# A change to a kernel

A Trainium2 kernel in Tile. Each change is traced through the code before it is run; then its result is given, and at the end why.

## The inputs

From the reference program:

~~~python
D_MODEL = 1024
BATCH = 1
SEQ = 512
DEPTH = 2
DEC_BATCH = 1
DEC_SEQ = 32
PAST_LEN = 256
CHUNK = 64
N_META = 16
N_MIXERS = 2
N_GLA_LAYERS = (DEPTH + 1) // 2
N_MLA_LAYERS = DEPTH // 2
D_FF = 2816
RMS_EPS = 1e-6
GLA_HEADS = 4
GLA_KEY_DIM = D_MODEL // 2
GLA_VALUE_DIM = D_MODEL
GLA_DK = GLA_KEY_DIM // GLA_HEADS
GLA_DV = GLA_VALUE_DIM // GLA_HEADS
GLA_GATE_RANK = 16
GLA_GATE_NORMALIZER = 16.0
GLA_BLOCK = CHUNK
GLA_IN_DIM = 2 * GLA_KEY_DIM + 2 * GLA_VALUE_DIM + GLA_GATE_RANK
MLA_HEADS = 8
MLA_Q_RANK = 384
MLA_KV_RANK = 256
MLA_NOPE = 128
MLA_ROPE = 64
MLA_V = 128
MLA_DOWN_DIM = MLA_Q_RANK + MLA_KV_RANK + MLA_ROPE
ROPE_THETA = 10000.0
Q_BLOCK = 128
kernel_name = "hybrid_gla_mla_macaron_stream_step"
~~~

The reference program's inputs, by name, type and shape:

~~~text
x_prompt: float32 [1, 512, 1024]
x_sample: float32 [1, 32, 1024]
state_gla: float32 [1, 1, 4, 128, 256]
cache_mla_latent: float32 [1, 1, 256, 256]
cache_mla_rope: float32 [1, 1, 256, 64]
meta_tokens: float32 [16, 1024]
ffn1_norm: float32 [2, 1024]
ffn1_w_gate: float32 [2, 1024, 2816]
ffn1_w_up: float32 [2, 1024, 2816]
ffn1_w_down: float32 [2, 2816, 1024]
mix_norm: float32 [2, 1024]
gla_w_in: float32 [1, 1024, 3088]
gla_w_gate_up: float32 [1, 16, 512]
gla_b_gate: float32 [1, 512]
gla_head_norm: float32 [1, 256]
gla_w_out: float32 [1, 1024, 1024]
mla_w_down: float32 [1, 1024, 704]
mla_q_norm: float32 [1, 384]
mla_w_uq: float32 [1, 384, 1536]
mla_kv_norm: float32 [1, 256]
mla_w_uk: float32 [1, 256, 8, 128]
mla_w_uv: float32 [1, 256, 8, 128]
mla_w_out: float32 [1, 1024, 1024]
ffn2_norm: float32 [2, 1024]
ffn2_w_gate: float32 [2, 1024, 2816]
ffn2_w_up: float32 [2, 1024, 2816]
ffn2_w_down: float32 [2, 2816, 1024]
final_norm: float32 [1024]
~~~

## The kernel

This version passes the check below. Parts that the changes do not touch are left out, as marked.

~~~python
from contextlib import ExitStack
from functools import partial
import numpy as np
import concourse.bass as bass
import concourse.tile as tile
from concourse import mybir
from concourse._compat import with_exitstack
F32 = mybir.dt.float32
F32R = mybir.dt.float32r
I32 = mybir.dt.int32
AF = mybir.ActivationFunctionType
ALU = mybir.AluOpType
AX = mybir.AxisListType
PSUM = bass.MemoryType.PSUM
P = 128
D = 1024
ND = D // P
SEQ, LS, META, PAST, CHUNK = 512, 32, 16, 256, 64
T = SEQ + LS + META
TQ = SEQ + LS
KP = META + SEQ
KPAD = KP + 48
KS = PAST + LS
D_FF = 2816
FT = D_FF // P
GROUPS = ((0, 8), (8, 15), (15, 22))
GH, MH = 4, 8
GATE = 16
EPS = 1e-6
HALF_T = ((0, T // 2), (T // 2, T))
HALF_Q = ((0, TQ // 2), (TQ // 2, TQ))
SCALE = (128 + 64) ** -0.5
NEG = -3.0e38
RSQ_MAGIC = float(0x5F3759DF - 2**22 - 2**30)
NORM_COLS = {}
# ... lines 36 to 40 left out
NCOLS = _c
V_COLS = (256 + GATE, 256, 256, 256)
V_PARTS = ((3, 3, 2), (4, 4), (4, 4), (4, 4))
def weight_plan():
    plan = []
    def ffn(i, l):
        for gi, (f0, f1) in enumerate(GROUPS):
            for f in range(f0, f1):
                plan.append((("g", i, l, f), 8))
                plan.append((("u", i, l, f), 8))
            for m in range(ND):
                plan.append((("d", i, l, gi, m), f1 - f0))
    ffn(1, 0)
    for h in range(GH):
        plan.extend((("v", h, j), nk * V_COLS[h] / P) for j, nk in enumerate(V_PARTS[h]))
        plan.append((("q", h), 8))
        plan.append((("k", h), 8))
# ... lines 58 to 78 left out
PLAN, WSIZE = weight_plan()
class Normed(list):
    def __init__(self, net, name, halves):
        self.net, self.w0, self.halves, self.y = net, NORM_COLS[name], halves, None
        self.squared, self.scaled = [0, 0], [False, False]
    def parts(self, m, hf):
        net, nc = self.net, self.net.nc
        c = slice(*self.halves[hf])
        if not self:
            self.extend((net.xtile(), net.xtile()) for _ in range(ND))
            self.y = net.np_.tile([P, T], F32, name="yn", tag="yn")
        hm, w = net.h[:, m, c], net.nv[:, self.w0 + m:self.w0 + m + 1]
        hi, lo = self[m]
        nc.scalar.activation(hi[:, c], hm, AF.Copy, scale=w)
        nc.vector.scalar_tensor_tensor(lo[:, c], hm, w, hi[:, c].bitcast(F32), op0=ALU.mult, op1=ALU.subtract)
    def square(self, hf):
        c0, c1 = self.halves[hf]
        m = self.squared[hf]
        self.net.square(self.net.h[:, m, c0:c1], c1 - c0, hf, m == 0)
        self.squared[hf] += 1
    def __call__(self, m, hf):
        self.parts(m, hf)
        self.square(hf)
    def scale(self, hf):
        c = slice(*self.halves[hf])
        if not self.scaled[hf]:
            while self.squared[hf] < ND:
                self.square(hf)
            self.net.rsqrt_mean(hf, self.y[:, c], c.stop - c.start, D)
            self.scaled[hf] = True
        return self.y[:, c]
class Net:
    def __init__(self, ctx, tc, a):
        self.tc, self.nc, self.a, self.ctx = tc, tc.nc, a, ctx
        E = lambda **k: ctx.enter_context(tc.tile_pool(**k))
# ... lines 114 to 117 left out
        self.ps = E(name="ps", bufs=4, space=PSUM)
        nc = self.nc
        self.h = self.g.tile([P, ND, T], F32, name="h")
        self.nv = self.g.tile([P, NCOLS], F32, name="nv")
        self.ident = self.g.tile([P, P], F32, name="ident")
        self.ones = self.g.tile([P, P], F32, name="ones")
# ... lines 124 to 126 left out
    def bank(self, tag="ps"):
        return self.ps.tile([P, 512], F32, name=tag, tag=tag, bufs=5 if tag == 's' else 3)
    def xtile(self):
        return self.xp.tile([P, T], F32R, name="x", tag="x")
    def split(self, hi, lo, src):
        self.nc.scalar.copy(hi, src)
        self.nc.vector.tensor_tensor(lo, src, hi.bitcast(F32), op=ALU.subtract)
    def load(self, key, pieces=1):
# ... lines 135 to 137 left out
        raw = self.w.tile([P, 8 * P], F32, name="raw", tag="raw", bufs=2)
        hi = self.w.tile([P, 8, P], F32R, name="whi", tag="whi")
        lo = self.w.tile([P, 8, P], F32R, name="wlo", tag="wlo")
# ... lines 141 to 145 left out
        return hi, lo
    def prefetch(self, *keys):
        for key in keys:
            self.early[key] = self.load(key)
    def mm(self, out, w, b0, xs, cols):
        hi, lo = w
        c = slice(*cols)
        n = len(xs)
        pe = self.nc.tensor
        for k, (xh, xl) in enumerate(xs):
            pe.matmul(out, hi[:, b0 + k, :], xh[:, c], start=k == 0, stop=False)
            pe.matmul(out, lo[:, b0 + k, :], xh[:, c], start=False, stop=False)
        for k, (xh, xl) in enumerate(xs):
            pe.matmul(out, hi[:, b0 + k, :], xl[:, c], start=False, stop=k == n - 1)
    def mm3(self, out, a, b, first, last):
        pe = self.nc.tensor
        pe.matmul(out, a[0], b[0], start=first, stop=False)
        pe.matmul(out, a[1], b[0], start=False, stop=False)
        pe.matmul(out, a[0], b[1], start=False, stop=last)
    def square(self, src, n, half, first):
        nc = self.nc
        if first:
            acc = self.np_.tile([P, 280], F32, name="acc", tag="acc")
            self.accs[half] = acc
            nc.scalar.activation(acc[:, :n], src, AF.Square)
        else:
            acc = self.accs[half]
            sq = self.np_.tile([P, 280], F32, name="sq", tag="sq")
            nc.scalar.activation(sq[:, :n], src, AF.Square)
            nc.vector.tensor_tensor(acc[:, :n], acc[:, :n], sq[:, :n], op=ALU.add)
    def rsqrt_mean(self, half, y, n, dim):
        nc = self.nc
        s = self.bank("s")
        nc.tensor.matmul(s[:, :n], self.ones, self.accs[half][:, :n], start=True, stop=True)
        vh = self.np_.tile([P, 280], F32, name="vh", tag="vh", bufs=1)
        t = self.np_.tile([P, 280], F32, name="t", tag="t", bufs=1)
        self.rsqrt(y, s[:, :n], vh[:, :n], t[:, :n], dim)
    def rsqrt(self, y, s, vh, t, dim):
        v, act = self.nc.vector, self.nc.scalar
        v.tensor_scalar(vh, s, -0.5 / dim, -0.5 * EPS, op0=ALU.mult, op1=ALU.add)
        v.tensor_scalar(y.bitcast(I32), vh.bitcast(I32), -0.5, RSQ_MAGIC, op0=ALU.mult, op1=ALU.add)
        for _ in range(3):
            if y.shape[-1] > 1:
                act.activation(t, y, AF.Square)
            else:
                v.tensor_tensor(t, y, y, op=ALU.mult)
            v.tensor_tensor(t, t, vh, op=ALU.mult)
            v.scalar_tensor_tensor(y, t, 1.5, y, op0=ALU.add, op1=ALU.mult)
    def ffn(self, i, l, xs, halves, after):
        nc = self.nc
        with self.tc.tile_pool(name=f"act{i}{l}", bufs=1) as ap, \
                self.tc.tile_pool(name=f"tmp{i}{l}", bufs=3) as tp:
            for gi, (f0, f1) in enumerate(GROUPS):
                acts = [(ap.tile([P, T], F32R, name=f"ah{j}", tag=f"ah{j}"),
                         ap.tile([P, T], F32R, name=f"al{j}", tag=f"al{j}")) for j in range(f1 - f0)]
# ... lines 201 to 203 left out
                L = {}
                for f, hf in order:
# ... lines 206 to 211 left out
                    G = self.bank()
                    U = self.bank("s")
                    self.mm(G[:, :n], wg, 0, xs, halves[hf])
                    sg = tp.tile([P, 280], F32, name="sg", tag="sg")
# ... lines 216 to 220 left out
                    av = tp.tile([P, 280], F32, name="av", tag="av")
# ... lines 222 to 227 left out
                L = {}
                for m, hf in order:
# ... lines 230 to 234 left out
                    Y = self.bank()
# ... lines 236 to 240 left out
    def gla_constants(self, one):
        nc, a = self.nc, self.a
        mask = one.tile([P, T], F32, name="rmask")
        causal = one.tile([P, P], mybir.dt.uint32, name="causal")
        causs = one.tile([48, 48], mybir.dt.uint32, name="causs")
        wgu = one.tile([GATE, 512], F32, name="wgu")
        for t, name in ((wgu, "wgu"), (mask, "rmask"), (causal, "causal"), (causs, "causs")):
            nc.sync.dma_start(t, a[name])
        aTs = [one.tile([P, P], F32, name=f"aT{j}") for j in range(3)]
        aTq = [one.tile([48, 48], F32, name=f"aTq{j}") for j in range(2)]
        for t in aTs + aTq:
            nc.gpsimd.memset(t, 0.0)
        facs = [one.tile([P, 16], F32, name=f"fac{j}") for j in range(2)]
        for t in facs:
            nc.gpsimd.memset(t, 1.0)
        onec = one.tile([P, 1], F32, name="onec")
        nc.gpsimd.memset(onec, 1.0)
        return mask, causal, causs, wgu, aTs, aTq, facs, onec
    def gla(self, xs, after, one, con):
# ... lines 260 to 263 left out
        with ExitStack() as es:
            E = lambda **k: es.enter_context(tc.tile_pool(**k))
# ... lines 266 to 268 left out
            gd = one.tile([GATE, T], F32, name="gd")
            yt = one.tile([P, 5], F32, name="yt")
            npair = 0
            outs = [None] * GH
            def wout(g):
                order = [(m, hf) for m in range(ND) for hf in (0, 1)]
                if g == 1:
                    order = order[:8] + [(m, 0) for m in range(4, 8)] + [(m, 1) for m in range(4, 8)]
                L = {}
                for m, hf in order:
                    if m // 2 not in L:
                        L[m // 2] = self.load(("go", g, m // 2))
                    c0, c1 = HALF_T[hf]
                    Y = self.bank()
                    self.mm(Y[:, :c1 - c0], L[m // 2], 4 * (m % 2), outs[2 * g] + outs[2 * g + 1], (c0, c1))
                    nc.vector.tensor_tensor(self.h[:, m, c0:c1], Y[:, :c1 - c0], self.h[:, m, c0:c1], op=ALU.add)
                    if g == 1:
                        after(m, hf)
            def values(h):
                nv_ = V_COLS[h]
                wv = [self.load(("v", h, j)) for j in range(len(V_PARTS[h]))]
                if h == 0:
                    xs.scale(0)
                    xs.scale(1)
                ks = []
                for w, nk in zip(wv, V_PARTS[h]):
                    wh, wl = (t.rearrange("p a b -> p (a b)") for t in w)
                    ks.extend((wh[:, k * nv_:(k + 1) * nv_], wl[:, k * nv_:(k + 1) * nv_]) for k in range(nk))
                v = two.tile([P, 5, 256], F32, name="v")
                for i in (0, 1, 2, 3, 4) if h == 0 else (4, 0, 1, 2, 3):
                    c0 = i * P
                    c1 = min(c0 + P, T)
                    m = c1 - c0
                    V = self.bank()
                    out = V[:m, :nv_]
                    for (xh, xl), (wh, wl) in zip(xs, ks):
                        nc.tensor.matmul(out, xh[:, c0:c1], wh, start=wh is ks[0][0], stop=False)
                        nc.tensor.matmul(out, xl[:, c0:c1], wh, start=False, stop=False)
                    for (xh, xl), (wh, wl) in zip(xs, ks):
                        nc.tensor.matmul(out, xh[:, c0:c1], wl, start=False, stop=wl is ks[-1][1])
                    y = yt[:m, i:i + 1]
                    if h == 0:
                        tr = self.bank("s")
                        nc.tensor.transpose(tr[:m, :P], xs.y[:, c0:c1], self.ident)
                        nc.scalar.copy(y, tr[:m, 0:1])
                        gt = two.tile([P, GATE], F32, name="gt")
                        nc.scalar.activation(gt[:m], V[:m, 256:nv_], AF.Copy, scale=y)
                    nc.scalar.activation(v[:m, i, :], V[:m, :256], AF.Copy, scale=y)
                    if h == 0:
                        tr = self.bank("s")
                        nc.tensor.transpose(tr[:GATE, :m], gt[:m], self.ident[:m, :m])
                        nc.scalar.copy(gd[:, c0:c1], tr[:GATE, :m])
                return v
            def queries_keys(h):
                qg = two.tile([P, T], F32, name="qg")
                kg = two.tile([P, T], F32, name="kg")
                wq = self.load(("q", h))
                wk = self.load(("k", h))
                for w, dst, s in ((wq, qg, 128 ** -0.5), (wk, kg, 1.0)):
                    for c0, c1 in HALF_T:
                        Q = self.bank()
                        self.mm(Q[:, :c1 - c0], w, 0, xs, (c0, c1))
                        nc.vector.scalar_tensor_tensor(dst[:, c0:c1], Q[:, :c1 - c0], s, xs.y[:, c0:c1],
                                                       op0=ALU.mult, op1=ALU.mult)
                return qg, kg
            def gates(h):
                ab = one.tile([P, T], F32, name="ab")
                mn = one.tile([P, T], F32, name="mn")
                b = nv[:, bg + h:bg + h + 1]
                for c0, c1 in HALF_T:
                    Z = self.bank()
# ... lines 340 to 348 left out
                E1 = two.tile([P, T], F32, name="E1")
                E2 = mn
                E3 = one.tile([P, T], F32, name="E3")
# ... lines 352 to 364 left out
                elab = two.tile([P, 4, 1], F32, name="elab")
# ... lines 366 to 368 left out
            for h in range(GH):
                state = two.tile([P, 256], F32, name="state")
                nc.scalar.dma_start(state, a["state"][h])
                if h == 0:
                    v = values(h)
                    E1, E2, E3, fac, elab = gates(h)
                    qg, kg = queries_keys(h)
                else:
                    E1, E2, E3, fac, elab = gates(h)
                    qg, kg = queries_keys(h)
                    v = values(h)
                kd = two.tile([P, T], F32, name="kd")
                for c0, c1 in HALF_T:
# ... lines 382 to 385 left out
                qS = one.tile([P, T], F32, name="qS")
                nc.gpsimd.tensor_copy(qS[:, SEQ:TQ], qg[:, SEQ:TQ])
                nc.gpsimd.memset(qS[:, TQ:], 0.0)
                kS = one.tile([P, SEQ], F32, name="kS")
# ... lines 390 to 394 left out
                kts = one.tile([48, P], F32, name="kts")
# ... lines 396 to 398 left out
                kt = two.tile([P, 4, P], F32, name="kt")
# ... lines 400 to 404 left out
                ss = two.tile([P, 16], F32, name="ss")
                def head_norm(i, O, m):
                    junk = one.tile([P, 256], F32, name="junk")
                    nc.scalar.activation(junk[:m], O[:m, :256], AF.Square, accum_out=ss[:m, i:i + 1])
                    y = two.tile([P, 1], F32, name="yo", bufs=4)
                    t1 = two.tile([P, 1], F32, name="t1")
                    t2 = two.tile([P, 1], F32, name="t2")
                    self.rsqrt(y[:m], ss[:m, i:i + 1], t1[:m], t2[:m], 256)
                    o = two.tile([P, 256], F32, name="on", bufs=5)
                    nc.scalar.activation(o[:m], O[:m, :256], AF.Copy, scale=y[:m])
                    on.append(o)
                at = aTq[h % 2]
                A = self.bank("s")
                nc.tensor.matmul(A[:48, :48], kg[:, SEQ:T], qg[:, SEQ:T], start=True, stop=True)
                nc.vector.copy_predicated(at, causs, A[:48, :48])
                O = self.bank("s")
# ... lines 421 to 423 left out
                U = self.bank("s")
                nc.tensor.matmul(U[:, :256], kts[LS:48, :], v[LS:48, 4, :], start=True, stop=True)
                S = two.tile([P, 256], F32, name="S", bufs=3)
                nc.scalar.copy(S, U[:, :256])
                U = self.bank("s")
                nc.tensor.matmul(U[:, :256], kts[:LS, :], v[:LS, 4, :], start=True, stop=True)
                Sn = one.tile([P, 256], F32, name="Sn")
                nc.vector.scalar_tensor_tensor(Sn, state, E1[:, TQ - 1:TQ], U[:, :256], op0=ALU.mult, op1=ALU.add)
                nc.scalar.dma_start(a["o_ss"][h], Sn)
                for p in range(4):
                    c0 = p * P
                    A = self.bank("s")
# ... lines 436 to 442 left out
                    O = self.bank("s")
# ... lines 444 to 446 left out
                    U = self.bank("s")
                    nc.tensor.matmul(U[:, :256], kt[:, p, :], v[:, p, :], start=True, stop=True)
                    S2 = two.tile([P, 256], F32, name="S", bufs=3)
                    nc.vector.scalar_tensor_tensor(S2, S, elab[:, p, :], U[:, :256], op0=ALU.mult, op1=ALU.add)
                    S = S2
                nc.scalar.dma_start(a["o_sp"][h], S)
                r = []
                for m in (2 * h, 2 * h + 1):
                    wr = self.load(("r", m))
                    rt = two.tile([P, T], F32, name="r")
                    for c0, c1 in HALF_T:
                        R = self.bank()
# ... lines 459 to 464 left out
                ot = [(op.tile([P, T], F32R, name="o", tag="o"), op.tile([P, T], F32R, name="o", tag="o")) for _ in range(2)]
                for i0, i1, c0, c1 in ((1, 3, 0, 256), (0, 1, SEQ, T), (3, 5, 256, SEQ)):
                    n = c1 - c0
                    for j in range(2):
                        tr = self.bank("s")
                        for i in range(i0, i1):
                            m = 48 if i == 0 else P
                            nc.tensor.transpose(tr[:, (i - i0) * P:(i - i0) * P + m], on[i][:m, j * P:(j + 1) * P],
                                                self.ident[:m, :m])
                        of = two.tile([P, 256], F32, name="of")
# ... lines 475 to 479 left out
    def temp(self, tag):
        return self.np_.tile([P, 280], F32, name=tag, tag=tag, bufs=1 if tag in ("vh", "t", "y") else 2)
    def rope(self, sw, u, dst, src, n, cols):
        nc = self.nc
        c = slice(*cols)
        for i in range(4):
            j = i ^ 1
            nc.scalar.copy(sw[32 * i:32 * i + 32, :n], src[32 * j:32 * j + 32, :n])
        nc.vector.tensor_tensor(u[:, :n], src[:, :n], self.cos[:, c], op=ALU.mult)
        nc.gpsimd.tensor_tensor(sw[:, :n], sw[:, :n], self.sin[:, c], op=ALU.mult)
        nc.vector.tensor_tensor(dst, u[:, :n], sw[:, :n], op=ALU.add)
    def softmax(self, pool, p, parts):
        nc = self.nc
        st = pool.tile([P, 8], F32, name="st", tag="st", bufs=4)
# ... lines 494 to 506 left out
    def mla_constants(self, one):
        nc, a = self.nc, self.a
        r1 = lambda sh, name: one.tile(sh, F32R, name=name)
# ... lines 510 to 515 left out
        self.cos = one.tile([P, T], F32, name="cos")
        self.sin = one.tile([P, T], F32, name="sin")
        nc.scalar.dma_start(self.cos, a["cos"])
        nc.scalar.dma_start(self.sin, a["sin"])
        with self.tc.tile_pool(name="mlc", bufs=1) as tp:
            latT = tp.tile([P, 2, PAST], F32, name="latT")
            lat = tp.tile([P, 2, 256], F32, name="lat")
            rpT = tp.tile([P, PAST], F32, name="rpT")
            zero = tp.tile([P, 2, 48], F32, name="zero")
# ... lines 525 to 534 left out
    def mla(self, xs, after, one, kp, rp, ks, rs, kt, cq):
# ... lines 536 to 538 left out
        with ExitStack() as es:
            E = lambda **k: es.enter_context(tc.tile_pool(**k))
            two = E(name="ml2", bufs=2)
            with tc.tile_pool(name="mlk", bufs=1) as kp:
                ck = kp.tile([P, 2, T], F32, name="ck")
                cn = kp.tile([P, 2, T], F32, name="cn")
                krf = kp.tile([P, T], F32, name="krf")
                cq = kp.tile([P, 3, TQ], F32, name="cq")
# ... lines 547 to 550 left out
                L = [self.load(("wd", 0)), self.load(("wd", 1))]
                xs.scale(0)
                xs.scale(1)
                for hf, (c0, c1) in enumerate(HALF_T):
                    n = c1 - c0
                    for m in range(2):
                        Y = self.bank()
# ... lines 558 to 560 left out
                    y = self.np_.tile([P, 280], F32, name="y", tag="y", bufs=1)
# ... lines 562 to 570 left out
                for hf, (c0, c1) in enumerate(HALF_T):
                    n = c1 - c0
                    Y = self.bank()
# ... lines 574 to 576 left out
                    sw, u = (kp.tile([P, 280], F32, name=x, tag=x, bufs=2) for x in ("sw", "ru"))
# ... lines 578 to 582 left out
                yq = self.np_.tile([P, T], F32, name="yn", tag="yn")
                L = [self.load(("wd", 3 + m)) for m in range(2)]
                for hf, (c0, c1) in enumerate(HALF_Q):
                    n = c1 - c0
                    for m in range(3):
                        if m == 2 and len(L) == 2:
                            L.append(self.load(("wd", 5)))
                        Y = self.bank()
# ... lines 591 to 607 left out
    def attention(self, es, two, cqs, yq, kph, kpl, rph, rpl, ksh, ksl, rsh, rsl, kth, ktl, after):
        nc, tc, a = self.nc, self.tc, self.a
        pe = nc.tensor
        E = lambda **k: es.enter_context(tc.tile_pool(**k))
        at = E(name="at", bufs=1)
        pw = (256, 384, 512, 576)
        pt = [at.tile([P, w], F32, name=f"p{t}") for t, w in enumerate(pw)]
        for t in range(4):
            nc.gpsimd.memset(pt[t][:, META + (t + 1) * P:], 0.0)
        q = {}
        def queries(pr):
            ha, hb = 2 * pr, 2 * pr + 1
            W = {}
            def rotary(c0, c1):
                if "r" not in W:
                    W["r"] = self.load(("qr", pr))
                    W["n"] = self.load(("qn", pr))
                    for h in (ha, hb):
                        q[h] = (self.xtile(), self.xtile(), self.xtile())
                n = c1 - c0
                c = slice(c0, c1)
                Y = self.bank()
                self.mm(Y[:, :n], W["r"], 0, cqs, (c0, c1))
                qf = self.temp("y")
                self.rope(self.temp("sq"), self.temp("acc"), qf[:, :n], Y, n, (c0, c1))
                ra, rb = q[ha][2], q[hb][2]
                nc.scalar.copy(ra[:64, c], qf[:64, :n])
                nc.vector.tensor_tensor(ra[64:, c], qf[:64, :n], ra[:64, c].bitcast(F32), op=ALU.subtract)
                nc.scalar.copy(rb[64:, c], qf[64:, :n])
                nc.vector.tensor_tensor(rb[:64, c], qf[64:, :n], rb[64:, c].bitcast(F32), op=ALU.subtract)
            def plain(j, h, c0, c1):
                n = c1 - c0
                c = slice(c0, c1)
                Y = self.bank()
                self.mm(Y[:, :n], W["n"], 3 * j, cqs, (c0, c1))
                qf = self.temp(("vh", "t")[j])
                nc.vector.tensor_tensor(qf[:, :n], Y[:, :n], yq[:, c], op=ALU.mult)
                self.split(q[h][0][:, c], q[h][1][:, c], qf[:, :n])
            return [f for c in HALF_Q for f in (partial(rotary, *c), partial(plain, 0, ha, *c), partial(plain, 1, hb, *c))]
        oS = {}
        def sample(g):
            flat = lambda t: t.rearrange("p a b -> p (a b)")
            V = {}
            def latent():
                w = self.load(("ukT", g))
                ql = self.bank("s")
                for j in range(4):
                    qh, qlo, _ = q[4 * g + j]
                    for r in range(2):
                        out = ql[:, r * P + j * LS:r * P + (j + 1) * LS]
                        b = 2 * j + r
                        self.mm3(out, (w[0][:, b, :], w[1][:, b, :]), (qh[:, SEQ:TQ], qlo[:, SEQ:TQ]), True, True)
                V["q"] = at.tile([P, 2, P], F32R, name="qlh"), at.tile([P, 2, P], F32R, name="qll")
                self.split(flat(V["q"][0]), flat(V["q"][1]), ql[:, :256])
                V["r"] = at.tile([P, P], F32R, name="qrs")
                for j in range(4):
                    src = q[4 * g + j][2]
                    d = slice(j * LS, (j + 1) * LS)
                    if j % 2 == 0:
                        nc.gpsimd.tensor_copy(V["r"][:, d], src[:, SEQ:TQ].bitcast(F32))
                    else:
                        nc.gpsimd.tensor_copy(V["r"][:64, d], src[64:, SEQ:TQ].bitcast(F32))
                        nc.gpsimd.tensor_copy(V["r"][64:, d], src[:64, SEQ:TQ].bitcast(F32))
            def weights():
                qlh, qll = V["q"]
                s = self.bank("s")
                for r in range(2):
                    self.mm3(s[:, :KS], (qlh[:, r, :], qll[:, r, :]), (ksh[:, r, :], ksl[:, r, :]), r == 0, False)
                pe.matmul(s[:, :KS], V["r"], rsh, start=False, stop=False)
                pe.matmul(s[:, :KS], V["r"][:64, :], rsl[:64, :], start=False, stop=True)
                V["p"] = at.tile([P, KS], F32, name="psm")
                self.softmax(at, V["p"], [(s, KS, 0)])
            def turn():
                p = V["p"]
                tr = self.bank("s")
                for j in range(3):
                    n = min(P, KS - j * P)
                    pe.transpose(tr[:n, j * P:(j + 1) * P], p[:, j * P:j * P + n], self.ident)
                pth, ptl = V["t"] = at.tile([P, 3, P], F32R, name="pth"), at.tile([P, 3, P], F32R, name="ptl")
                self.split(flat(pth[:, :2, :]), flat(ptl[:, :2, :]), tr[:, :256])
                self.split(pth[:LS, 2, :], ptl[:LS, 2, :], tr[:LS, 256:384])
            def mix():
                pth, ptl = V["t"]
                ol = self.bank("s")
                for r in range(2):
                    for j in range(3):
                        n = min(P, KS - j * P)
                        rc = slice(r * P, (r + 1) * P)
                        self.mm3(ol[:, rc], (kth[:n, j, rc], ktl[:n, j, rc]), (pth[:n, j, :], ptl[:n, j, :]), j == 0, j == 2)
                V["o"] = at.tile([P, 2, P], F32R, name="qlh"), at.tile([P, 2, P], F32R, name="qll")
                self.split(flat(V["o"][0]), flat(V["o"][1]), ol[:, :256])
            def out():
                w = self.load(("uv", g))
                olh, oll = V["o"]
                o = self.bank("s")
                for j in range(4):
                    d = slice(j * LS, (j + 1) * LS)
                    for r in range(2):
                        b = 4 * r + j
                        self.mm3(o[:, d], (w[0][:, b, :], w[1][:, b, :]), (olh[:, r, d], oll[:, r, d]), r == 0, r == 1)
                oS[g] = at.tile([P, P], F32, name="oS")
                nc.scalar.copy(oS[g], o[:, :P])
            return [latent, weights, turn, mix, out]
        kt, vt = {}, {}
        def keys(h):
            def half(c0, c1):
                if c0 == 0:
                    kt[h] = two.tile([P, KP], F32R, name="kh", tag="kh"), two.tile([P, KP], F32R, name="kl", tag="kl")
                    W.append(self.load(("uk", h)))
                kh, kl = kt[h]
                Y = self.bank()
                self.mm(Y[:, :c1 - c0], W[0], 0, [(kph[:, r, :], kpl[:, r, :]) for r in range(2)], (c0, c1))
                self.split(kh[:, c0:c1], kl[:, c0:c1], Y[:, :c1 - c0])
            W = []
            return [partial(half, 0, KP // 2), partial(half, KP // 2, KP)]
        def values(pr):
            def piece(i):
                if i == 0:
                    vt[pr] = at.tile([P, 5, 256], F32R, name="vh"), at.tile([P, 5, 256], F32R, name="vl")
                    W.append(self.load(("uvp", pr)))
                vh, vl = vt[pr]
                n = P if i < 4 else 64
                c = slice(i * P, i * P + n)
                Y = self.bank()
                for r in range(2):
                    w = tuple(t[:, 2 * r:2 * r + 2, :].rearrange("p a b -> p (a b)") for t in W[0])
                    self.mm3(Y[:n, :256], (kph[:, r, c], kpl[:, r, c]), w, r == 0, r == 1)
                self.split(vh[:n, i, :], vl[:n, i, :], Y[:n, :256])
            W = []
            return [partial(piece, i) for i in range(5)]
        def scores(h, t):
            (qh, ql, qr), k = q[h], kt[h]
            hi = slice(0, 64) if h % 2 == 0 else slice(64, P)
            n = META + (t + 1) * P
            cols = [(0, n)] if n <= 512 else [(0, 272), (272, n)]
            qc = slice(t * P, (t + 1) * P)
            parts = []
            for c0, c1 in cols:
                s = self.bank("s")
                o = s[:, :c1 - c0]
                kc = slice(c0, c1)
                self.mm3(o, (qh[:, qc], ql[:, qc]), (k[0][:, kc], k[1][:, kc]), True, False)
                pe.matmul(o, qr[:, qc], rph[:, kc], start=False, stop=False)
                pe.matmul(o, qr[hi, qc], rpl[hi, kc], start=False, stop=True)
                parts.append((s, c1 - c0, c0))
            s, m, _ = parts[-1]
            nc.vector.memset(s[:64, m - 64:m], NEG)
            self.softmax(at, pt[t], parts)
        pT = {}
        def transposes(h, t):
            if t == 0:
                pT[h] = (at.tile([P, 4, 512], F32R, name="pTh"), at.tile([P, 4, 512], F32R, name="pTl"),
                         at.tile([64, P], F32R, name="eh"), at.tile([64, P], F32R, name="el"))
            pTh, pTl, eh, el = pT[h]
            nj = min(t + 2, 4)
            tr = self.bank("s")
            for j in range(nj):
                pe.transpose(tr[:, j * P:(j + 1) * P], pt[t][:, j * P:(j + 1) * P], self.ident)
            src = tr[:, :nj * P].rearrange("p (j c) -> p j c", c=P)
            self.split(pTh[:, :nj, t * P:(t + 1) * P], pTl[:, :nj, t * P:(t + 1) * P], src)
            if t == 3:
                tr = self.bank("s")
                pe.transpose(tr[:64, :P], pt[t][:, 512:576], self.ident)
                self.split(eh, el, tr[:64, :P])
        outs = {}
        def weigh(h):
            pTh, pTl, eh, el = pT[h]
            vh, vl = vt[h // 2]
            hc = slice((h % 2) * P, (h % 2) * P + P)
            O = self.bank()
            pe.matmul(O, vh[:, 0, hc], pTh[:, 0, :], start=True, stop=False)
            pe.matmul(O, vl[:, 0, hc], pTh[:, 0, :], start=False, stop=False)
            for j in range(1, 4):
                c = slice(P * (j - 1), 512)
                self.mm3(O[:, c], (vh[:, j, hc], vl[:, j, hc]), (pTh[:, j, c], pTl[:, j, c]), False, False)
            self.mm3(O[:, 384:512], (vh[:64, 4, hc], vl[:64, 4, hc]), (eh, el), False, False)
            pe.matmul(O, vh[:, 0, hc], pTl[:, 0, :], start=False, stop=True)
            oh, ol = self.xtile(), self.xtile()
            self.split(oh[:, :SEQ], ol[:, :SEQ], O)
            outs[h] = oh, ol
        def wout(heads):
            nk = len(heads)
            per = 8 // nk
            W = {}
            def piece(m, hf):
                if not W:
                    for h in heads:
                        j = h % 4
                        self.split(outs[h][0][:, SEQ:TQ], outs[h][1][:, SEQ:TQ], oS[h // 4][:, j * LS:(j + 1) * LS])
                if m // per not in W:
                    W[m // per] = self.load(("mo", heads[0], m // per))
                c0, c1 = HALF_Q[hf]
                Y = self.bank()
                self.mm(Y[:, :c1 - c0], W[m // per], nk * (m % per), [outs[h] for h in heads], (c0, c1))
                nc.vector.tensor_tensor(self.h[:, m, c0:c1], Y[:, :c1 - c0], self.h[:, m, c0:c1], op=ALU.add)
                if heads[-1] == MH - 1:
                    after(m, hf)
            if heads[-1] == MH - 1:
                return [partial(piece, m, hf) for hf in (0, 1) for m in range(ND)]
            return [partial(piece, m, hf) for m in range(ND) for hf in (0, 1)]
        def weave(main, fill):
            n = len(main)
            for i, f in enumerate(main):
                f()
                for g in fill[len(fill) * i // n:len(fill) * (i + 1) // n]:
                    g()
        for f in keys(0) + queries(0):
            f()
        weave([partial(scores, 0, t) for t in range(4)], keys(1) + values(0))
        wo = wout((0, 1)), wout((2, 3))
        fill = [queries(1) + keys(2), sample(0) + keys(3), values(1) + queries(2) + keys(4), keys(5) + wo[0][:8],
                values(2) + queries(3) + keys(6) + wo[0][8:], sample(1) + keys(7), values(3) + wo[1][:8], wo[1][8:]]
        for h in range(MH):
            main = []
            for t in range(4):
                main.append(partial(transposes, h, t))
                if h < MH - 1:
                    main.append(partial(scores, h + 1, t))
            weave(main, fill[h])
            weigh(h)
        for f in wout((4, 5, 6, 7)):
            f()
@with_exitstack
def tile_stream_step(ctx: ExitStack, tc: tile.TileContext, a: dict):
    nc = tc.nc
    net = Net(ctx, tc, a)
    nc.sync.dma_start(net.nv, a["nv"])
    xs = Normed(net, "f1_0", HALF_T)
    nc.scalar.copy(net.ident[:, :8], net.ones[:, :8])
    def x_in(k0, k1, hf):
        c0, c1 = HALF_T[hf]
        nc.sync.dma_start(net.h[:, k0:k1, c0:c1], a["xT"][:, k0:k1, c0:c1])
    def early(key, pieces):
        net.early[key] = net.load(key, pieces)
    x_in(0, 2, 0)
    xs.parts(0, 0)
    xs.parts(1, 0)
    early(("g", 1, 0, 0), 4)
    x_in(2, 8, 0)
    for m in range(2, ND):
        xs.parts(m, 0)
    early(("u", 1, 0, 0), 4)
    early(("g", 1, 0, 1), 2)
    early(("u", 1, 0, 1), 2)
    x_in(0, 4, 1)
    x_in(4, 8, 1)
    for m in range(ND):
        xs.parts(m, 1)
    nc.sync.dma_start(net.ident, a["ident"])
    ys = Normed(net, "mix_0", HALF_T)
    xs2 = Normed(net, "f2_0", HALF_T)
    with tc.tile_pool(name="gl1", bufs=1) as one:
        con = net.gla_constants(one)
        net.ffn(1, 0, xs, HALF_T, ys)
        net.gla(ys, xs2, one, con)
    xs = Normed(net, "f1_1", HALF_T)
    net.ffn(2, 0, xs2, HALF_T, xs)
    ys = Normed(net, "mix_1", HALF_T)
    xs2 = Normed(net, "f2_1", HALF_Q)
    with tc.tile_pool(name="ml1", bufs=1) as one:
        con = net.mla_constants(one)
        net.ffn(1, 1, xs, HALF_T, ys)
        net.mla(ys, xs2, one, *con)
    w0 = NORM_COLS["final"]
    def final(m, hf):
        c0, c1 = HALF_Q[hf]
        n = c1 - c0
        net.square(net.h[:, m, c0:c1], n, hf, m == 0)
        if m == ND - 1:
            y = net.np_.tile([P, 280], F32, name="y", tag="y", bufs=1)
            net.rsqrt_mean(hf, y[:, :n], n, D)
            for k in range(ND):
                nc.vector.scalar_tensor_tensor(net.h[:, k, c0:c1], net.h[:, k, c0:c1], net.nv[:, w0 + k:w0 + k + 1],
                                               y[:, :n], op0=ALU.mult, op1=ALU.mult)
                nc.sync.dma_start(a["o_y"][:, k, c0:c1], net.h[:, k, c0:c1])
    net.ffn(2, 1, xs2, HALF_Q, final)
def _blocks(w, nk):
    return w.reshape(nk, P, -1).transpose(1, 0, 2)
def _pack(i):
    out = np.empty(WSIZE, np.float32)
    w_in, go = i["gla_w_in"][0], i["gla_w_out"][0]
    wd, uq = i["mla_w_down"][0], i["mla_w_uq"][0].reshape(384, MH, 192)
    uk, uv, mo = i["mla_w_uk"][0], i["mla_w_uv"][0], i["mla_w_out"][0]
    for key, (off, n) in PLAN.items():
        t = key[0]
        if t in ("g", "u"):
            w = i[f"ffn{key[1]}_w_{'gate' if t == 'g' else 'up'}"][key[2]]
            b = _blocks(w[:, key[3] * P:(key[3] + 1) * P], 8)
        elif t == "d":
            f0, f1 = GROUPS[key[3]]
            m = key[4]
            b = _blocks(i[f"ffn{key[1]}_w_down"][key[2]][f0 * P:f1 * P, m * P:(m + 1) * P], f1 - f0)
        elif t in ("q", "k", "r"):
            c = {"q": 0, "k": 512, "r": 2048}[t] + key[1] * P
            b = _blocks(w_in[:, c:c + P], 8)
        elif t == "v":
            h, j = key[1:]
            w = w_in[:, 1024 + 256 * h:1280 + 256 * h]
            if h == 0:
                w = np.concatenate([w, w_in[:, 3072:]], 1)
            k0, nk = sum(V_PARTS[h][:j]), V_PARTS[h][j]
            b = w[P * k0:P * (k0 + nk)].reshape(nk, P, -1).transpose(1, 0, 2)
        elif t == "go":
            g, c = key[1:]
            b = go[512 * g:512 * g + 512, 256 * c:256 * c + 256].reshape(4, P, 2, P).transpose(1, 2, 0, 3)
        elif t == "wd":
            m = key[1]
            if m < 2:
                w = wd[:, 384 + m * P:384 + (m + 1) * P]
            elif m == 2:
                w = np.concatenate([wd[:, 640:704], wd[:, 640:704]], 1)
            else:
                w = wd[:, (m - 3) * P:(m - 2) * P]
            b = _blocks(w, 8)
        elif t == "qr":
            b = _blocks(uq[:, 2 * key[1]:2 * key[1] + 2, 128:].reshape(384, P), 3)
        elif t == "qn":
            b = uq[:, 2 * key[1]:2 * key[1] + 2, :128].reshape(3, P, 2, P).transpose(1, 2, 0, 3)
        elif t == "ukT":
            b = uk[:, 4 * key[1]:4 * key[1] + 4, :].reshape(2, P, 4, P).transpose(3, 2, 0, 1)
        elif t == "uk":
            b = uk[:, key[1]].reshape(2, P, P).transpose(1, 0, 2)
        elif t == "uvp":
            b = uv[:, 2 * key[1]:2 * key[1] + 2, :].reshape(2, P, 256).transpose(1, 0, 2)
        elif t == "uv":
            b = uv[:, 4 * key[1]:4 * key[1] + 4, :].reshape(2, P, 4, P).transpose(1, 0, 2, 3)
        else:
            h, c = key[1:]
            nk = 2 if h < 4 else 4
            w = D // (nk // 2 * 2) if nk == 4 else D // 2
            b = mo[P * h:P * (h + nk), w * c:w * c + w].reshape(nk, P, w // P, P).transpose(1, 2, 0, 3)
        out[off:off + P * n] = b.reshape(-1)
    return out
def _cols(v):
    return np.asarray(v).reshape(-1, P).T
def _constants():
    ident = np.eye(P, dtype=np.float32)
    rmask = np.ones((P, T), np.float32)
    rmask[:, :SEQ:CHUNK] = 0
    rmask[:, SEQ] = 0
    rmask[:, TQ] = 0
    j, i = np.arange(P)[:, None], np.arange(P)[None, :]
    causal = ((j <= i) & (j // CHUNK == i // CHUNK)).astype(np.uint32)
    j, i = np.arange(48)[:, None], np.arange(48)[None, :]
    causs = ((j <= i) & ((j < LS) == (i < LS))).astype(np.uint32)
    pos = np.concatenate([META + np.arange(SEQ), PAST + np.arange(LS), np.arange(META)]).astype(np.float32)
    half = 32
    inv = (np.float32(10000.0) ** (-np.arange(half, dtype=np.float32) / np.float32(half))).astype(np.float32)
    ang = (pos[None, :] * inv[:, None]).astype(np.float32).astype(np.float64)
    cos = np.tile(np.cos(ang), (4, 1)).astype(np.float32)
    sin = np.concatenate([-np.sin(ang), np.sin(ang)] * 2).astype(np.float32)
    return dict(ident=ident, rmask=rmask, causal=causal, causs=causs, cos=cos, sin=sin)
_OUTS = {"o_y": (P, ND, TQ), "o_sp": (GH, P, 256), "o_ss": (GH, P, 256), "o_lat": (P, 2, T), "o_rope": (64, T)}
def arrange(inputs):
    i = {k: np.asarray(v) for k, v in inputs.items()}
    x = np.concatenate([i["x_prompt"][0], i["x_sample"][0], i["meta_tokens"]], 0)
    nv = np.concatenate([_cols(i["ffn1_norm"][0]), _cols(i["mix_norm"][0]), _cols(i["ffn2_norm"][0]),
                         _cols(i["ffn1_norm"][1]), _cols(i["mix_norm"][1]), _cols(i["ffn2_norm"][1]),
                         _cols(i["final_norm"]), _cols(i["gla_b_gate"][0]), _cols(i["gla_head_norm"][0]),
                         _cols(i["mla_q_norm"][0]), _cols(i["mla_kv_norm"][0])], 1)
    lat, rp = i["cache_mla_latent"][0, 0], i["cache_mla_rope"][0, 0]
    arrays = dict(
        xT=x.T.reshape(ND, P, T).transpose(1, 0, 2), W=_pack(i), nv=nv,
        wgu=i["gla_w_gate_up"][0],
        state=i["state_gla"][0, 0], latT=lat.T.reshape(2, P, PAST).transpose(1, 0, 2),
        lat=lat.reshape(2, P, 256).transpose(1, 0, 2), rpT=np.concatenate([rp.T, rp.T], 0), **_constants())
    return {k: np.ascontiguousarray(v) for k, v in arrays.items()}
def results(r):
    y = r["o_y"].transpose(1, 0, 2).reshape(D, TQ).T
    lat = r["o_lat"].transpose(1, 0, 2).reshape(256, T).T
    rp = r["o_rope"].T
    prompt = lambda z: np.concatenate([z[TQ:], z[:SEQ]], 0)[None, None]
    f = np.ascontiguousarray
    return (f(y[None, :SEQ]), f(y[None, SEQ:]), f(r["o_sp"][None, None]), f(r["o_ss"][None, None]),
            f(prompt(lat)), f(prompt(rp)), f(lat[None, None, SEQ:TQ]), f(rp[None, None, SEQ:TQ]))
def kernel(**inputs):
    import concourse.bacc as _bacc
    from concourse.bass_utils import run_bass_kernel_spmd as _run
    nc = _bacc.Bacc("TRN2", target_bir_lowering=False, num_devices=1)
    arrays = arrange(inputs)
    aps = {k: nc.dram_tensor(k, v.shape, mybir.dt.from_np(v.dtype), kind="ExternalInput").ap() for k, v in arrays.items()}
    for k, s in _OUTS.items():
        aps[k] = nc.dram_tensor(k, s, F32, kind="ExternalOutput").ap()
    with tile.TileContext(nc) as tc:
        tile_stream_step(tc, aps)
    r = _run(nc, [arrays], core_ids=[0])
    return results({k: np.asarray(r.results[0][k]) for k in _OUTS})
~~~

## The check

Each version is built for the chip and then run in the instruction-level simulator with its race detector on. The run must end, and the outputs must be finite and agree with the reference within bounds. A version can fail by a data race, a semaphore race, a deadlock, NaN or inf, wrong values, a read of memory that it has not written, or a refusal by the build. The simulator fills memory that was never written with NaN and refuses most reads of bytes that still belong to an earlier tile. Tile gives a tile its slot at its first write; tiles of one tag take their slots in the order in which the code first writes them, while other ready work may be reordered; a deadlock over slots is found when the kernel is built.

## Change 1, to the kernel above

~~~diff
--- before.py
+++ after.py
@@ -811,12 +811,15 @@
                 f()
                 for g in fill[len(fill) * i // n:len(fill) * (i + 1) // n]:
                     g()
-        for f in keys(0) + queries(0):
+        v0 = values(0)
+        for f in keys(0) + keys(1) + v0[:2] + queries(0):
             f()
-        weave([partial(scores, 0, t) for t in range(4)], keys(1) + values(0))
+        weave([partial(scores, 0, t) for t in range(4)], v0[2:] + queries(1))
         wo = wout((0, 1)), wout((2, 3))
-        fill = [queries(1) + keys(2), sample(0) + keys(3), values(1) + queries(2) + keys(4), keys(5) + wo[0][:8],
-                values(2) + queries(3) + keys(6) + wo[0][8:], sample(1) + keys(7), values(3) + wo[1][:8], wo[1][8:]]
+        sa, sb = sample(0), sample(1)
+        q2 = queries(2)
+        fill = [keys(2) + sa[:1] + keys(3), sa[1:2] + values(1) + sa[2:3] + q2[:3], sa[3:4] + q2[3:] + sa[4:] + keys(4), keys(5) + wo[0][:8],
+                values(2) + queries(3) + keys(6) + wo[0][8:], sb + keys(7), values(3) + wo[1][:8], wo[1][8:]]
         for h in range(MH):
             main = []
             for t in range(4):
@@ -934,7 +937,7 @@
         else:
             h, c = key[1:]
             nk = 2 if h < 4 else 4
-            w = D // (nk // 2 * 2) if nk == 4 else D // 2
+            w = 8 // nk * P
             b = mo[P * h:P * (h + nk), w * c:w * c + w].reshape(nk, P, w // P, P).transpose(1, 2, 0, 3)
         out[off:off + P * n] = b.reshape(-1)
     return out
~~~

### Trace

1. The diff, in order.
 a. `v0 = values(0)`; the prologue becomes `keys(0) + keys(1) + v0[:2] + queries(0)`. It touches tags "kh"/"kl" (pool `two`, bufs 2), "vh"/"vl" (pool `at`, bufs 1), the "ps" banks (3) and weight tiles.
 b. The first weave's filler becomes `v0[2:] + queries(1)`. It touches the "x" tiles for heads 2 and 3.
 c. `sa, sb` and `q2` hold closures. `fill[0]` becomes `keys(2) + sa[:1] + keys(3)`. `fill[1]` becomes `sa[1:2] + values(1) + sa[2:3] + q2[:3]`. `fill[2]` becomes `sa[3:4] + q2[3:] + sa[4:] + keys(4)`. `fill[5]` uses `sb`.
 d. The "mo" packing width becomes `8 // nk * P`.

2. Hunk d. For nk=2 the new width is 4*128 = 512, and the old was D//2 = 512. For nk=4 the new width is 2*128 = 256, and the old was D//(4//2*2) = 1024//4 = 256. The packed bytes are identical.

3. Hunk a, the closures. Does slicing a list break the shared state? `values(pr)` keeps `W` and `vt[pr]`, and piece 0 fills both. v0[0] runs in the prologue, before v0[2:], so `W[0]` and `vt[0]` exist when read. `keys(h)` fills `W` when c0 == 0, which runs first. In the prologue "kh" gets k0 and k1, two tiles in two slots. The five pieces use i = 0..4, as before. No name is read before it is set.

4. Hunk b. `scores(1, t)` in h=0 reads q[1], set by `queries(0)`. `latent` of `sample(0)` reads `q[4 * g + j]`, j = 0..3, so heads 0 to 3. `queries(1)` now completes in the weave before h=0, so these exist. The "x" buffer count is set on left-out lines of `__init__`, so no "x" total is formed here.

5. Hunk c, `fill[0]`: five entries over eight main entries (T00,S10,T01,S11,T02,S12,T03,S13). The slices 5*i//8 place entry 0 at i=1, 1 at i=3, 2 at i=4, 3 at i=6, 4 at i=7. The first half of `keys(3)` is therefore emitted after T03 but before S13. "kh" has two slots, and k3 needs the one of k1, which S13 still reads. Does this close a cycle?
 The blocked instruction is the copy into `kh`, which holds one "ps" bank Y. S13 uses "s" banks, q[1], k1 and `pt[3]`, and none of these waits on k3. S13 is other ready work and can be scheduled ahead, after which k1 is released. On the printed lines this is a stall and not a cycle.

6. Hunk c, `fill[1]`: ten entries, order weights, values(1) pieces 0..4, turn, three of `q2`. Main at h=1 is T10,S20,T11,S21,T12,S22,T13,S23, and `weigh(h)` comes only after the whole weave: `weave(main, fill[h])`, then `weigh(h)`. The slices 10*i//8 give i=0: entry 0; i=1: entry 1; i=2: entry 2; i=3: entries 3 and 4; i=4: entry 5; i=5: entry 6; i=6: entry 7; i=7: entries 8 and 9. All five pieces of `values(1)` are emitted before `weigh(1)`.

7. Who still needs the old value tile? `weigh` takes `vh, vl = vt[h // 2]`. For h=1 that is vt[0]. The tiles come from `at.tile([P, 5, 256], F32R, name="vh")` in `E(name="at", bufs=1)`, so one slot each for "vh" and "vl". vt[0] cannot be released until the matmuls of `weigh(1)` have read it. The first write of vt[1], the copy in piece 0 `self.split(vh[:n, i, :], ...)`, must wait for that.
 Before the diff, `values(1)` was in `fill[2]`, after `weigh(1)`; `values(2)` in `fill[4]` follows `weigh(3)` and `values(3)` in `fill[6]` follows `weigh(5)`. The single slot suited that order.

8. Can `weigh(1)` simply be scheduled ahead, as S13 could in step 5? It begins with `O = self.bank()`, tag "ps", and `bank` gives that tag `bufs=5 if tag == 's' else 3`, so three slots. Tiles of one tag are first written in code order. The "ps" tiles between `weigh(0)` and `weigh(1)` are, in order:
 - Y of values(1) pieces 0, 1, 2, 3, 4;
 - Y of q2's rotary and two plains;
 - then O of `weigh(1)`.
 
 Trip by trip: piece 0 writes Y into one bank; its split cannot write vt[1], so the bank stays held. Piece 1 writes a second bank; its split targets the same unplaced tile. Piece 2 takes the third bank, likewise. Piece 3's Y finds no free "ps" slot. Piece 4, the three q2 banks and O all queue behind it by tag order.

9. The chain, checked for an exit. O of `weigh(1)` waits for the earlier "ps" tiles to be placed. Those wait for a bank held by pieces 0 to 2. Those banks are released once their splits have read them. The splits wait for the slot of vt[0], and vt[0] waits for `weigh(1)`.
 Could a different tag or slot save it? `weigh` calls `bank()` with the default "ps", as the pieces do, so the "s" banks do not help. Could vt[1] get its own storage under a separate tag? The code calls `name="vh"` afresh per pair in a bufs=1 pool, the same way it calls "pTh" per head, and in this pool repeated names share a slot. No exit is left.

10. Remaining places. `sb` in `fill[5]` is the same closure list as before. `sa[3:4]`, mix, reads `V["t"]` set by turn in h=1; out reads `V["o"]` from mix; `wo[0]` at h=3 reads `oS[0]`, set in h=2. `q2[3:]` supplies the remaining half of heads 4 and 5 before `keys(4)` and `scores(4)` at h=3. The dataflow of these is in order.

11. Weighing. The packing and the closures are sound, and the early `keys(3)` is only a stall. The early `values(1)` needs the single "vh" slot that `weigh(1)` still reads, while its pieces fill all three "ps" banks ahead of that `weigh`. The cycle holds on every schedule that keeps the tag order, and would be met when slots are assigned at build. The forecast is a deadlock.

Verdict before the run: it deadlocks (chance of passing: 4 in 100).

### Result

The version deadlocked.

~~~text
DeadlockException: Deadlock detected!
Tile vh_17554 (needed by I-17569, InstTensorCopy from kernel.py::132) is waiting for a slot of tag 'vh' (without tag= or offset=, a tile's tag is its name) of pool 'at' (bufs=1); all of that tag's slots are held by vh_16948.
Tile ps_17608 (needed by I-17609, InstMatmult from kernel.py::162) is waiting for a slot of tag 'ps' (without tag= or offset=, a tile's tag is its name) of pool 'ps' (bufs=3); all of that tag's slots are held by ps_17562, ps_17577, ps_17599.
Tile pTh_17780 (needed by I-17787, InstTensorCopy from kernel.py::132) is waiting for a slot of tag 'pTh' (without tag= or offset=, a tile's tag is its name) of pool 'at' (bufs=1); all of that tag's slots are held by pTh_17516.
Tile whi_18041 (needed by I-18044, InstTensorCopy from kernel.py::132) is waiting for a slot of tag 'whi' (without tag= or offset=, a tile's tag is its name) of pool 'w' (bufs=4); all of that tag's slots are held by whi_17557, whi_17668, whi_17674, whi_17963.
Tile s_17977 (needed by I-17978, InstMatmult from kernel.py::162) is waiting for a slot of tag 's' (without tag= or offset=, a tile's tag is its name) of pool 'ps' (bufs=5); all of that tag's slots are held by s_17784, s_17825, s_17882, s_17949, s_17956.
Tile eh_17782 (needed by I-17958, InstTensorCopy from kernel.py::132) is waiting for a slot of tag 'eh' (without tag= or offset=, a tile's tag is its name) of pool 'at' (bufs=1); all of that tag's slots are held by eh_17518.
Tile raw_18255 (needed by I-18258, InstDMACopy from kernel.py::141) is waiting for a slot of tag 'raw' (without tag= or offset=, a tile's tag is its name) of pool 'w' (bufs=2); all of that tag's slots are held by raw_18040, raw_18087.
If the tiles on a line above must be live at the same time, raise bufs= for their tag or give some of them another tag.
  line 994, in kernel: with tile.TileContext(nc) as tc:
~~~

## Trying a fix

Steps 7 to 9 found this fault. `vh_17554` is the new pair's tile, `vh_16948` the one `weigh(1)` reads; `ps_17562`, `ps_17577` and `ps_17599` fill tag 'ps' (bufs=3). A repair must emit `values(1)` after `weigh(1)` and before `weigh(2)`; `fill[2]` does so without more storage.

~~~diff
--- before.py
+++ after.py
@@ -819,5 +819,5 @@
         sa, sb = sample(0), sample(1)
         q2 = queries(2)
-        fill = [keys(2) + sa[:1] + keys(3), sa[1:2] + values(1) + sa[2:3] + q2[:3], sa[3:4] + q2[3:] + sa[4:] + keys(4), keys(5) + wo[0][:8],
+        fill = [keys(2) + sa[:1] + keys(3), sa[1:3] + q2[:3], sa[3:4] + values(1) + q2[3:] + sa[4:] + keys(4), keys(5) + wo[0][:8],
                 values(2) + queries(3) + keys(6) + wo[0][8:], sb + keys(7), values(3) + wo[1][:8], wo[1][8:]]
         for h in range(MH):
~~~

`weigh(1)` no longer has value pieces ahead of it on 'ps', so it can release the old pair. The three banks of `q2[:3]` need only temporaries and "x" slots, which the scores of head 2 can free without 'ps'. The weights of `q2` now stay live across two weaves beside those of `values(1)`: three sets against `whi` bufs=4. Left-out lines hide the "x" count, a small remaining risk. Chance of passing: 90 in 100.

The patched version passed the check.

The run passed, so the order cures the cycle; it was not run on a chip. The patch gives up the overlap of `values(1)` with head 1's weave and keeps the other moves, none tested alone. "must emit" is too strong: a second slot for "vh" and "vl", given space, also breaks the cycle. "need only temporaries" omits the weight tiles. The printed lines also do not show that the scores of head 2 are what frees the "x" slots: the oldest query tiles are those of heads 0 and 1, whose readers are their own scores and `latent`. The "x" count remains unknown; no other printed place needs mending.

## Why change 1 failed

Tiles of one tag are first written in code order, a rule given with the check. So no `ps` bank may wait on a slot whose release needs a later `ps` bank, once such waits can take all the banks. Before the change `values(1)` stood in `fill[2]`, after `weigh(1)`, which protected the single slots of "vh" and "vl".

On a chip. The build stops while the instructions are being ordered, so no program exists and nothing reaches a chip.

The trace in hindsight. Steps 7 to 9 decided it, and they hold. Which value piece holds which bank in the message is likely. The weave slices of steps 5 and 6 recount correctly. Step 4 left the "x" total open because the lines of `__init__` that set its slot count are left out; it played no part in the finding. Step 5 judged `keys(3)` in `fill[0]` a stall; no line of the message names `kh`, and the patched version keeps it there and passed.

To carry over. When work is moved earlier in a hand-woven order, check for each tag that it writes, whatever its bufs, whether the last reader of the tile whose slot it must take now comes later in the code, and whether that reader needs a slot of a tag which the moved work can fill first.
